# A change to a kernel

A Trainium2 kernel in raw Bass. Each change is traced through the code before it is run; then its result is given, and at the end why.

## The inputs

From the reference program:

~~~python
D_MODEL = 1024
BATCH = 1
SEQ = 512
DEPTH = 1
DEC_BATCH = 8
DEC_SEQ = 16
PAST_LEN = 512
CHUNK = 64
Q_BLOCK = 128
MIX_WIDTH = D_MODEL
SB_HEADS = 8
SB_HEAD_DIM = MIX_WIDTH // 2 // SB_HEADS
SB_WIDTH = SB_HEADS * SB_HEAD_DIM
MLA_HEADS = 8
MLA_NOPE_DIM = 64
MLA_ROPE_DIM = 32
MLA_V_DIM = (MIX_WIDTH - SB_WIDTH) // MLA_HEADS
MLA_WIDTH = MLA_HEADS * MLA_V_DIM
MLA_Q_RANK = 384
MLA_KV_RANK = 256
MLA_QK_DIM = MLA_NOPE_DIM + MLA_ROPE_DIM
MLA_SCALE = MLA_QK_DIM ** -0.5
ROPE_BASE = 10000.0
IN_SPLITS = (SB_WIDTH, 2 * SB_WIDTH, 3 * SB_WIDTH,
             3 * SB_WIDTH + MLA_Q_RANK, 3 * SB_WIDTH + MLA_Q_RANK + MLA_KV_RANK)
IN_WIDTH = 3 * SB_WIDTH + MLA_Q_RANK + MLA_KV_RANK + MLA_ROPE_DIM
PEER_HEADS = 8
PEER_N_KEYS = 128
PEER_N_EXPERTS = PEER_N_KEYS * PEER_N_KEYS
PEER_KEY_DIM = 256
PEER_HALF = PEER_KEY_DIM // 2
PEER_TOPK = 16
PEER_TOKEN_BLOCK = 256
ADA_SCALE = 0.5
NORM_EPS = 1e-6
kernel_name = 'sb_mla_peer_streaming_encoder_step'
def setup_inputs(seed: int = 0) -> dict:
    key = jax.random.key(seed)
    ks = iter(jax.random.split(key, 40))
    f32 = jnp.float32
    def nrm(shape, scale):
        return jax.random.normal(next(ks), shape, f32) * scale
    def gain(shape):
        return 1.0 + 0.02 * jax.random.normal(next(ks), shape, f32)
    L, D = DEPTH, D_MODEL
    return {
        'x_prompt': nrm((BATCH, SEQ, D), 1.0),
        'x_sample': nrm((DEC_BATCH, DEC_SEQ, D), 1.0),
        'c_prompt': nrm((BATCH, D), 1.0),
        'c_sample': nrm((DEC_BATCH, D), 1.0),
        'cache_sb_k': nrm((L, DEC_BATCH, PAST_LEN, SB_HEADS, SB_HEAD_DIM), 1.0),
        'cache_sb_v': nrm((L, DEC_BATCH, PAST_LEN, SB_HEADS, SB_HEAD_DIM), 1.0),
        'cache_mla_ckv': nrm((L, DEC_BATCH, PAST_LEN, MLA_KV_RANK), 1.0),
        'cache_mla_krope': nrm((L, DEC_BATCH, PAST_LEN, MLA_ROPE_DIM), 1.0),
        'w_ada': nrm((L, D, 6 * D), ADA_SCALE * D ** -0.5),
        'b_ada': nrm((L, 6 * D), 0.01),
        'g_mix_pre': gain((L, D)),
        'g_mix_post': gain((L, D)),
        'g_ffn_pre': gain((L, D)),
        'g_ffn_post': gain((L, D)),
        'w_in': nrm((L, D, IN_WIDTH), D ** -0.5),
        'g_q_lat': gain((L, MLA_Q_RANK)),
        'g_kv_lat': gain((L, MLA_KV_RANK)),
        'w_uq': nrm((L, MLA_Q_RANK, MLA_HEADS * MLA_QK_DIM), MLA_Q_RANK ** -0.5),
        'w_uk': nrm((L, MLA_KV_RANK, MLA_HEADS, MLA_NOPE_DIM), MLA_KV_RANK ** -0.5),
        'w_uv': nrm((L, MLA_KV_RANK, MLA_HEADS, MLA_V_DIM), MLA_KV_RANK ** -0.5),
        'g_sb_out': gain((L, SB_WIDTH)),
        'g_mla_out': gain((L, MLA_WIDTH)),
        'w_out': nrm((L, MIX_WIDTH, D), MIX_WIDTH ** -0.5),
        'w_peer_q': nrm((L, D, PEER_HEADS * PEER_KEY_DIM), D ** -0.5),
        'sub_keys_1': nrm((L, PEER_N_KEYS, PEER_HALF), PEER_HALF ** -0.5),
        'sub_keys_2': nrm((L, PEER_N_KEYS, PEER_HALF), PEER_HALF ** -0.5),
        'u_experts': nrm((L, PEER_N_EXPERTS, D), D ** -0.5),
        'v_experts': nrm((L, PEER_N_EXPERTS, D), 1.0),
    }
def setup_inputs(seed=0):
    import zlib
    import numpy as np
    out = dict(_drawn_inputs(seed))
    spreads = {}
    factors = {'g_ffn_post': 8.0, 'g_q_lat': 2.751}
    for name, (base, spread) in spreads.items():
        noise = np.random.default_rng([zlib.crc32(name.encode()), seed]).standard_normal(out[name].shape)
        drawn = base * np.exp(spread * noise) if base else spread * noise
        out[name] = jnp.asarray(drawn.astype(out[name].dtype))
    for name, factor in factors.items():
        out[name] = (out[name] * factor).astype(out[name].dtype)
    return out
~~~

## The kernel

This version passes the check below. Parts that the changes do not touch are left out, as marked.

~~~python
import math
from contextlib import ExitStack
import numpy as np
import concourse.bass as bass
from concourse import mybir
F32 = mybir.dt.float32
U32 = mybir.dt.uint32
BF16 = mybir.dt.bfloat16
F32R = mybir.dt.float32r
ALU = mybir.AluOpType
ACT = mybir.ActivationFunctionType
AX_X = mybir.AxisListType.X
P = 128
D = 1024
KD = D // P
# ... lines 16 to 20 left out
N = SEQ + NSEQ * STEP
# ... lines 22 to 24 left out
GT = 2
DT = NT - GT
DN = DT * P
CHUNK = 64
H = 8
HD = 64
# ... lines 31 to 35 left out
QK = HD + ROPE
LAT = QR + KVR + ROPE
INW = 3 * SBW + LAT
NKEYS = 128
TOPK = 16
# ... lines 41 to 49 left out
HI, LO = 0, 1
PASSES = ((HI, HI), (HI, LO), (LO, HI))
# ... lines 52 to 67 left out
def constant_table():
    t = np.zeros((P, NCONST), np.float32)
    def put(name, a):
        at, n = CCOL[name]
# ... lines 72 to 90 left out
class Step:
    def __init__(self, eng, sem, at=0):
        self.eng, self.sem, self.n = eng, sem, at
# ... lines 94 to 97 left out
    def wait(self, n=None):
        self.eng.wait_ge(self.sem, self.n if n is None else n)
def build(nc, A):
# ... lines 101 to 103 left out
    def sb(name, kb, shape, dt=F32):
        return nc.alloc_sbuf_tensor_at(name, shape, dt, offset=BASE + int(kb * KB))
    def run(phase):
        mine = {}
        def sem(name):
            if name not in mine:
                mine[name] = nc.alloc_semaphore(name)
            return mine[name]
        phase(nc, A, env | {"sem": sem, "env": env})
        nc.clear_and_free_semaphores(list(mine.values()))
        nc.all_engine_barrier()
    with ctx:
        PS = ctx.enter_context(nc.psum_tensor("PS", [P, 8, 512], F32))
        const = sb("const", 0, [P, NCONST])
        C = {k: const[:, a:a + n] for k, (a, n) in CCOL.items()}
        ident = C["ident"]
# ... lines 120 to 128 left out
        env = dict(locals())
# ... lines 130 to 133 left out
def phase_condition_and_project(nc, A, env):
    sb, sem, PS, ident = (env[k] for k in ("sb", "sem", "PS", "ident"))
# ... lines 136 to 140 left out
    win = [[sb(f"win_{'hl'[s]}{i}", 102 + 32 * i + 16 * s, [P, KD * SBW], F32R) for s in (HI, LO)] for i in range(2)]
# ... lines 142 to 180 left out
    with nc.Block() as block:
# ... lines 182 to 218 left out
        def _(act):
# ... lines 220 to 232 left out
            def normed(t):
                if t >= 2:
                    act.wait_ge(xT_psum, 2 * (t - 1))
                act.activation(xn[t % 2][:], x[:, t, :], ACT.Copy, scale=stat[:, 2, t:t + 1]).then_inc(xn_ready, 1)
            def upper(t):
                cols = slice(t * P, (t + 1) * P)
                act.wait_ge(hT_ready, 2 * (t + 1))
                act.activation(hin[HI][:, :, cols], hT[:, :, cols], ACT.Copy).then_inc(h_hi, 1)
            def keys(t):
# ... lines 242 to 245 left out
                act.activation(ktok[t % 2][:], PS[:, t % 2, :], ACT.Copy).then_inc(tok_ready[0], 1)
# ... lines 247 to 252 left out
            def upper_columns(g, i=0):
# ... lines 254 to 258 left out
                act.activation(win[g % 2][HI][:, half(g, i)], raw[:, half(g, i)], ACT.Copy).then_inc(w_hi, 1)
# ... lines 260 to 284 left out
            for t in range(NT):
                act.wait_ge(tok_psum[2], t + 1)
                act.activation(lat[:, t, 0:LAT // 2], PS[:, t % 2, 0:LAT // 2], ACT.Copy).then_inc(tok_ready[2], 1)
            upper_columns(4)
        @block.tensor
        def _(pe):
            pe.wait_ge(const_in, 16)
            pe.wait_ge(vec_in, 16 * len(VECTORS))
            pe.transpose(PS[:, 1, 0:NV], vrow[:], ident[0:NV, 0:NV]).then_inc(small_T, 1)
            pe.wait_ge(c_in, 32)
            pe.transpose(PS[:, 0, 0:NC_ * KD], crow[:], ident[0:NC_ * KD, 0:NC_ * KD]).then_inc(small_T, 1)
# ... lines 296 to 304 left out
            def turn(t):
                pe.wait_ge(xn_ready, t + 1)
                for b in range(2):
                    if t >= 2:
                        pe.wait_ge(hT_ready, 2 * (t - 2) + b + 1)
                    for j in range(4):
                        k = 4 * b + j
                        mm = pe.transpose(PS[:, 4 + 2 * (t % 2) + b, j * P:(j + 1) * P], xn[t % 2][:, k * P:(k + 1) * P], ident)
                    mm.then_inc(xT_psum, 1)
# ... lines 314 to 365 left out
        def _(dve):
# ... lines 367 to 377 left out
            dve.tensor_scalar(stat[:, 1, 0:NT], stat[:, 0, 0:NT], 1.0 / D, EPS, ALU.mult, ALU.add).then_inc(x_rstd, 1)
# ... lines 379 to 395 left out
            def lower(t):
                cols = slice(t * P, (t + 1) * P)
                dve.wait_ge(h_hi, t + 1)
                dve.tensor_tensor(hin[LO][:, :, cols], hT[:, :, cols], hin[HI][:, :, cols], ALU.subtract).then_inc(h_lo, 1)
# ... lines 400 to 439 left out
def phase_latents(nc, A, env):
    sb, sem, PS, C, ident = (env[k] for k in ("sb", "sem", "PS", "C", "ident"))
    vecT, stat, lat, junk, qT = (env[k] for k in ("vecT", "stat", "lat", "junk", "qT"))
    CQ, CK = QR // P, KVR // P
# ... lines 444 to 486 left out
    with nc.Block() as block:
# ... lines 488 to 512 left out
        def _(act):
# ... lines 514 to 521 left out
            for t in range(NT):
                act.activation(lat[:, t, nq:nkv], lat[:, t, nq:nkv], ACT.Copy, scale=stat[:, 5, t:t + 1]).then_inc(qn_ready, 1)
            def latent_columns(t):
# ... lines 525 to 528 left out
                if t < PT:
                    act.activation(kmT[HD:QK, :, t * P:(t + 1) * P], src.unsqueeze(1).broadcast_to((ROPE, H, P)), ACT.Copy).then_inc(kr_evac, 1)
                else:
                    act.activation(krT[:], PS[0:QK, 1, KVR:KVR + P], ACT.Copy).then_inc(kr_evac, 1)
            latent_columns(0)
            for t in range(NT):
# ... lines 535 to 537 left out
                act.activation(qtok[t % 2][:].rearrange("p (a b) -> p a b", a=2), PS[:, 2:4, 0:H * QK // 2], ACT.Copy).then_inc(up_ready, 1)
# ... lines 539 to 541 left out
                act.activation(qmT[:, 0:4, t * P:(t + 1) * P], PS[0:QK, 4, :].rearrange("p (h n) -> p h n", h=4), ACT.Copy).then_inc(qm_ready[0], 1)
            for i in range(0, NITEM, 2):
                act.wait_ge(item_psum[0], i // 2 + 1)
                act.activation(*item_target(i), ACT.Copy).then_inc(item_ready[0], 1)
        @block.tensor
        def _(pe):
            def latents(t):
# ... lines 549 to 561 left out
                pe.transpose(PS[0:QK, 1, KVR:KVR + P], krpad[:, t, :], ident).then_inc(cl_psum, 1)
# ... lines 563 to 615 left out
        def _(dve):
# ... lines 617 to 632 left out
            dve.sem_inc(kr_ready, 1)
# ... lines 634 to 643 left out
            for t in range(NT):
# ... lines 645 to 662 left out
                dve.sem_inc(rot_ready, 1)
# ... lines 664 to 668 left out
def phase_prompt_attention(nc, A, env):
    sb, sem, PS, C, ident = (env[k] for k in ("sb", "sem", "PS", "C", "ident"))
# ... lines 671 to 687 left out
    S = {n: sem("pa_" + n) for n in names}
# ... lines 689 to 693 left out
    with nc.Block() as block:
# ... lines 695 to 705 left out
        def _(act):
# ... lines 707 to 724 left out
            def transposed(r, dst, psum, done, used):
# ... lines 726 to 729 left out
                act.activation(dst[:, 0, 0:i + 1, :], PS[:, 4, 0:W(r)].rearrange("p (k n) -> p k n", n=P), ACT.Copy).then_inc(S[done], 1)
# ... lines 731 to 734 left out
            for r, (i, hp) in enumerate(ROUNDS):
# ... lines 736 to 741 left out
                act.activation(omT[:, hp, i * P:(i + 1) * P], PS[:, 7, 0:P], ACT.Copy).then_inc(S["om_out"], 1)
# ... lines 743 to 746 left out
        def _(pe):
# ... lines 748 to 755 left out
            def mla_scores(r):
# ... lines 757 to 763 left out
                mm.then_inc(S["s_psum"], 1)
# ... lines 765 to 808 left out
        def _(dve):
            def start(r):
                w = W(r)
                dve.wait_ge(S["s_psum"], r + 1)
# ... lines 813 to 839 left out
            for r, (i, hp) in enumerate(ROUNDS):
# ... lines 841 to 849 left out
                dve.tensor_tensor(t2[:, :, 0:w], PS[:, 0:2, 0:w], t2[:, :, 0:w], ALU.subtract).then_inc(S["logit"], 1)
# ... lines 851 to 866 left out
def phase_sample_attention(nc, A, env):
    sb, sem, PS, C, ident = (env[k] for k in ("sb", "sem", "PS", "C", "ident"))
    stat, qT, kT, qmT, ckvT, krT, qabsT, osT, omT = (env[k] for k in ("stat", "qT", "kT", "qmT", "ckvT", "krT", "qabsT", "osT", "omT"))
    KBLK, CQ, CK = PAST // P, SBW // P, KVR // P
# ... lines 871 to 892 left out
    S = {n: sem("sa_" + n) for n in names}
    IN = {n: [sem(f"sa_{n}{i}") for i in range(2)] for n in ("kc_in", "vc_in", "cc_in", "kr_in", "new_in")}
    turn = [S["turn0"], S["turn1"]]
# ... lines 896 to 901 left out
    def loop(eng, body):
        with eng.Fori(0, NSEQ // 2 - 1) as pair:
            body(pair, 0, True, True)
            body(pair, 1, True, True)
        body(NSEQ // 2 - 1, 0, True, False)
        body(NSEQ // 2 - 1, 1, False, False)
# ... lines 908 to 927 left out
    def evacuate_first(eng, copy, mine, i):
        for n in range(KV):
            if (i * KV + n) % 2 == mine:
                eng.wait_ge(S["turned"], i * KV + n + 1)
                copy(*cache_target(n, mine)).then_inc(turn[mine], 1)
    def evacuate(eng, copy, mine, pair, e, ns, caches):
        for n in ns:
            if parity(e, n, caches) == mine:
                eng.wait_ge(S["turned"], piece(pair, e, n, caches) + 1)
                copy(*(weight_target(n, mine) if n < OWN else cache_target(n - OWN, mine))).then_inc(turn[mine], 1)
    with nc.Block() as block:
        @block.sync
        def _(sp):
# ... lines 941 to 955 left out
            with sp.Fori(1, NSEQ // 2) as it:
                for e in range(2):
                    sp.wait_ge(S["turned"], it * (2 * PER) + ((e - 2) * PER + KV))
# ... lines 959 to 973 left out
        def _(act):
# ... lines 975 to 977 left out
            act.sem_inc(turn[0], 1)
            act.sem_inc(S["ol_out"], 1)
# ... lines 980 to 994 left out
            def body(pair, e, more, caches):
# ... lines 996 to 998 left out
                act.activation(olatT[:, :, :, bass.ds(b * STEP, STEP)],
                               PS[:, 7, 0:CK * P].rearrange("p (c h q) -> p c h q", c=CK, h=H), ACT.Copy).then_inc(S["ol_out"], 1)
# ... lines 1001 to 1017 left out
        def _(pe):
            def turn_piece(out, ins, bank, before):
                pe.wait_ge(turn[bank], before)
                for k, (o, i, idn) in enumerate(zip(out, ins, [ident] * len(ins))):
                    mm = pe.transpose(o, i, idn)
                mm.then_inc(S["turned"], 1)
            def cache_pieces(e, count, ns, bank_of, before):
                for n in ns:
                    bank = bank_of(n)
                    if n < CQ:
                        src, arrived, rows, width = kc[e], "kc_in", P, slice(n * P, (n + 1) * P)
                    elif n < CQ + CK:
                        src, arrived, rows, width = cc[e], "cc_in", P, slice((n - CQ) * P, (n - CQ + 1) * P)
                    else:
                        src, arrived, rows, width = kr[e], "kr_in", QK, slice(0, QK)
# ... lines 1033 to 1036 left out
            pe.wait_ge(turn[0], (KV + 1) // 2 + 1)
            pe.wait_ge(turn[1], KV // 2 + 1)
            def scores(b):
# ... lines 1040 to 1052 left out
                pe.matmul(s_new, qrot[:], wide(krT[:, bass.ds(b * STEP, STEP)]), start=False, stop=True).then_inc(S["s_psum"], 1)
            scores(0)
            cache_pieces(1, 16, range(KV), lambda n: (KV + n) % 2, lambda n: (KV + n) // 2 + 1)
            def body(pair, e, more, caches):
                b = pair * 2 + e
                for w, (src, need) in enumerate(((pr, "p_ready"), (t2, "a_ready"))):
# ... lines 1059 to 1067 left out
                    pe.wait_ge(turn[bank], before(pair, e, n, caches) + 1)
                    pe.wait_ge(turn[1 - bank], before(pair, e, n + 1, caches) + 1)
                    if w == 0:
                        pe.wait_ge(IN["new_in"][e], pair * 32 + 32)
# ... lines 1072 to 1077 left out
                    else:
                        pe.wait_ge(IN["vc_in"][e], pair * 16 + 16)
# ... lines 1080 to 1092 left out
            for h in range(H):
                rows = slice((h % 2) * HD, (h % 2 + 1) * HD)
# ... lines 1095 to 1099 left out
        def _(dve):
            def copy(dst, src):
                return dve.tensor_copy(dst, src)
            def queries(b):
                for j in range(2):
                    rows = slice(j * HD, (j + 1) * HD)
# ... lines 1106 to 1109 left out
                dve.tensor_copy(qabs[:].rearrange("p c (h q) -> p c h q", q=STEP), qabsT[:, :, :, bass.ds(b * STEP, STEP)]).then_inc(S["q_ready"], 1)
                dve.tensor_copy(qrot[:].rearrange("p (h q) -> p h q", q=STEP), qmT[:, :, new_cols(b)]).then_inc(S["q_ready"], 1)
            dve.sem_inc(turn[1], 1)
            dve.sem_inc(S["os_out"], 1)
# ... lines 1114 to 1116 left out
            def weights(b, weights_turned):
                dve.wait_ge(S["s_psum"], b + 1)
# ... lines 1119 to 1128 left out
                if weights_turned is not None:
                    dve.wait_ge(S["turned"], weights_turned)
                dve.tensor_tensor_scan(t2[:, ::-1], C["ones"][:, 0:1].broadcast_to((P, KEYS)), t1[:, ::-1], 0.0, ALU.mult, ALU.add).then_inc(S["tail"], 1)
                dve.wait_ge(S["tail"], b + 1)
                dve.tensor_tensor(t2[:], z, t2[:], ALU.subtract).then_inc(S["logit"], 1)
# ... lines 1134 to 1136 left out
            def body(pair, e, more, caches):
# ... lines 1138 to 1145 left out
                for j in range(2):
                    rows = slice(j * HD, (j + 1) * HD)
# ... lines 1148 to 1153 left out
def phase_merge(nc, A, env):
    sb, sem, PS, C, ident = (env[k] for k in ("sb", "sem", "PS", "C", "ident"))
# ... lines 1156 to 1170 left out
    S = {n: sem("mg_" + n) for n in names}
# ... lines 1172 to 1178 left out
    with nc.Block() as block:
# ... lines 1180 to 1194 left out
        def _(act):
            for g, (o, _) in enumerate(groups):
                act.activation(sq[:, g * CW:(g + 1) * CW, :], o[:], ACT.Square).then_inc(S["squared"], 1)
            for i in range(4):
                act.wait_ge(S["row_psum"], i + 1)
                act.activation((gmix, gffn)[i // 2][:, i % 2, :].rearrange("p (b n) -> p b n", b=2),
                               PS[:, 4:6, :] if i % 2 else PS[:, 6:8, :], ACT.Copy).then_inc(S["row_ready"], 1)
# ... lines 1202 to 1216 left out
            for t in range(NT):
# ... lines 1218 to 1222 left out
                act.activation(xn[t % 2][:], x[:, t, :], ACT.Copy, scale=stat[:, 5, t:t + 1]).then_inc(S["xn_ready"], 1)
# ... lines 1224 to 1226 left out
        def _(pe):
# ... lines 1228 to 1258 left out
            def turn(t):
                pe.wait_ge(S["xn_ready"], t + 1)
                if t == 0:
                    pe.wait_ge(S["row_ready"], 4)
                for b in range(2):
                    if t >= 2:
                        pe.wait_ge(S["h_ready"], 2 * (t - 2) + b + 1)
                    for j in range(4):
                        k = 4 * b + j
                        mm = pe.transpose(PS[:, 4 + 2 * (t % 2) + b, j * P:(j + 1) * P], xn[t % 2][:, k * P:(k + 1) * P], ident)
                    mm.then_inc(S["xT_psum"], 1)
# ... lines 1270 to 1286 left out
        def _(dve):
# ... lines 1288 to 1305 left out
            def factor(row, t, squared, var, sqrt, done):
                dve.wait_ge(S[squared], t + 1)
                dve.tensor_scalar(stat[:, row, t:t + 1], stat[:, row, t:t + 1], 1.0 / D, EPS, ALU.mult, ALU.add).then_inc(S[var], 1)
# ... lines 1309 to 1332 left out
def phase_keys(nc, A, env):
    sb, sem, PS, C, ident = (env[k] for k in ("sb", "sem", "PS", "C", "ident"))
# ... lines 1335 to 1338 left out
    SHORT = TOPK // 2
# ... lines 1340 to 1361 left out
    names = "sk_psum sk_ready q_ready s_psum s_ready topped ranked gate_exp gates sel_psum sel_ready0 sel_ready1 h_psum h_turned hot_ready hot_used picking picked step".split()
    S = {n: sem("pk_" + n) for n in names}
    S["q_psum"] = env["q_psum"]
    skey_raw = env["skey_raw"]
    with nc.Block() as block:
# ... lines 1367 to 1370 left out
        def _(pool):
# ... lines 1372 to 1375 left out
            for t in range(NT - 1):
                pool.wait_ge(S["hot_ready"], t + 1)
                sync(pool.tensor_tensor(hot[:], hot[:], topf[t % 2][:].unsqueeze(3).broadcast_to((P, NQ, TOPK, TOPK)), ALU.mult))
                src = hot
                for half in halves:
                    w = half.shape[2]
                    ins = pool.tensor_tensor(half[:], src[:, :, 0:w, :], src[:, :, w:2 * w, :], ALU.add)
                    if src is hot:
                        ins.then_inc(S["hot_used"], 1)
                        pool.wait_ge(S["hot_used"], t + 1)
# ... lines 1386 to 1395 left out
        def _(act):
            act.wait_ge(S["sk_psum"], 1)
            act.activation(skey[:].rearrange("p i n -> p (i n)"), PS[:, 7, 0:2 * P], ACT.Copy).then_inc(S["sk_ready"], 1)
            def queries(t, g):
                act.wait_ge(S["q_psum"], t * (NQ // 4) + g + 1)
                if t >= 2:
                    act.wait_ge(S["s_psum"], 4 * (t - 1))
                act.activation(qp[t % 2][:, 4 * g:4 * g + 4, :], PS[:, g % 2, :].rearrange("p (m n) -> p m n", m=4), ACT.Copy
                               ).then_inc(S["q_ready"], 1)
            for t in range(NT):
                queries(t, 0)
                for g in range(4):
# ... lines 1408 to 1411 left out
                    act.wait_ge(S["s_psum"], 4 * t + g + 1)
                    act.activation(sc[t % 2][:, 4 * g:4 * g + 4, :], PS[:, 2 + g, :].rearrange("p (m e) -> p m e", e=NKEYS),
                                   ACT.Copy).then_inc(S["s_ready"], 1)
            for n in range(2 * GT):
                t, b = divmod(n, 2)
                act.wait_ge(S["h_psum"], n + 1)
                act.activation(htok[:, t, b * 512:(b + 1) * 512], PS[:, b, :], ACT.Copy).then_inc(S["h_turned"], 1)
            act.wait_ge(S["ranked"], NT)
            act.activation(pick[:, :, 2, :], pick[:, :, 2, :], ACT.Exp).then_inc(S["gate_exp"], 1)
            for t in range(1, DT, 2):
                act.wait_ge(S["sel_psum"], t + 1)
                act.activation(sel[:, :, t * P:(t + 1) * P], PS[:, 7, 0:3 * P].rearrange("p (i n) -> p i n", i=3), ACT.Copy
                               ).then_inc(S["sel_ready1"], 1)
        @block.tensor
        def _(pe):
            pe.wait_ge(env["sk_in"], 32)
            for i in range(2):
                mm = pe.transpose(PS[:, 7, i * P:(i + 1) * P], skey_raw[:, i, :], ident)
# ... lines 1430 to 1442 left out
            for t in range(NT):
                queries(t, 0)
                for g in range(4):
# ... lines 1446 to 1455 left out
                    mm.then_inc(S["s_psum"], 1)
            pe.wait_ge(S["q_ready"], NT * (NQ // 4))
            for n in range(2 * GT):
# ... lines 1459 to 1461 left out
                for j in range(4):
                    mm = pe.transpose(PS[:, b, j * P:(j + 1) * P], hT[:, 4 * b + j, t * P:(t + 1) * P], ident)
                mm.then_inc(S["h_psum"], 1)
            pe.wait_ge(S["gates"], 1)
            for t in range(DT):
                if t >= 2:
                    pe.wait_ge(S[f"sel_ready{t % 2}"], t // 2)
                for i in range(3):
                    mm = pe.transpose(PS[:, 6 + t % 2, i * P:(i + 1) * P], pick[:, GT + t, i, :], ident)
                mm.then_inc(S["sel_psum"], 1)
        @block.vector
        def _(dve):
# ... lines 1474 to 1477 left out
            def top16(values, width, out, index, rows):
                spare = rest[:, 0:NQ * width].rearrange("p (m e) -> p m e", m=NQ)
                for m in rows:
                    step(dve.max(out[:, m, 0:8], values[:, m, :]))
                step.wait()
                for m in rows:
# ... lines 1484 to 1486 left out
                for m in rows:
                    step(dve.max(out[:, m, 8:16], spare[:, m, :]))
                step.wait()
                for m in rows:
# ... lines 1491 to 1493 left out
            for t in range(NT):
                for g in range(4):
                    dve.wait_ge(S["s_ready"], 4 * t + g + 1)
                    ins = top16(sc[t % 2], NKEYS, top, topi, range(4 * g, 4 * g + 4))
# ... lines 1498 to 1505 left out
                rows = cand[:, :, TOPK:TOPK + (SHORT - 1) * SHORT].rearrange("p h (a b) -> p h a b", b=SHORT)
                step(dve.tensor_tensor(rows, one[:, :, 1:SHORT].unsqueeze(3).broadcast_to((P, H, SHORT - 1, SHORT)),
# ... lines 1508 to 1516 left out
                dve.tensor_tensor(pick[:, t, 2, :].rearrange("p (h k) -> p h k", h=H), best[:], peak.unsqueeze(2).broadcast_to((P, H, TOPK)),
                                  ALU.subtract).then_inc(S["ranked"], 1)
# ... lines 1519 to 1525 left out
                sync(dve.tensor_tensor(work[:, 1, :], place[:], work[:, 1, :], ALU.subtract))
                sync(dve.tensor_scalar(rank[:, :, 1, :], by_head(work[:, 1, :]), 0.0, None, ALU.max))
                if t:
                    dve.wait_ge(S["hot_used"], t)
                if t == NT - 1:
                    dve.wait_ge(S["picked"], NT - 1)
                dve.tensor_tensor(hot[:], rank[:].rearrange("p h i k -> p (h i) k").unsqueeze(2).broadcast_to((P, NQ, TOPK, TOPK)),
                                  slot[:].unsqueeze(1).broadcast_to((P, NQ, TOPK, TOPK)), ALU.is_equal).then_inc(S["hot_ready"], 1)
            dve.wait_ge(S["hot_ready"], NT)
# ... lines 1535 to 1549 left out
            dve.tensor_tensor(gate, gate, totals.unsqueeze(3).broadcast_to((P, NT, H, TOPK)), ALU.mult).then_inc(S["gates"], 1)
            dve.wait_ge(S["gates"], 1)
            dve.tensor_copy(egate[:], pick[:, 0:GT, 2, :])
            number = work[:].rearrange("p i n -> p (i n)").rearrange("p (t n) -> p t n", t=GT)
            sync(dve.scalar_tensor_tensor(out=number, in0=pick[:, 0:GT, 0, :], scalar=float(NKEYS), in1=pick[:, 0:GT, 1, :],
# ... lines 1555 to 1559 left out
TB = 64
PARTS = 4
SLOTS = GT * H * TOPK
LAG = 2 * TOPK
AHEAD = 3
def gather_order():
    steps = [("u", k) for k in range(LAG)]
    for k in range(SLOTS):
        steps.append(("v", k))
        if k + LAG < SLOTS:
            steps.append(("u", k + LAG))
    return steps
def gather(pool, A, eidx, steps, rows, row_in, n):
    kind, k = steps[n]
    t, j = divmod(k, H * TOPK)
    slot = n % len(rows)
    pool.indirect_dma_start(out=rows[slot][:], out_offset=None, in_=A["u_experts" if kind == "u" else "v_experts"][0],
# ... lines 1577 to 1582 stand in the diff
    first = [sb(f"first{i}", 66 + 2 * i, [P, G, NKEYS]) for i in range(G)]
    second = [sb(f"second{i}", 74 + 2 * i, [P, G, NKEYS]) for i in range(G)]
    h = [sb("h_hi", 82, [P, KD, DN], F32R), sb("h_lo", 94, [P, KD, DN], F32R)]
    dense = hT[:, :, GT * P:N]
# ... lines 1587 to 1604 stand in the diff
                body(pair * (2 * PB) + i * G + (e * PB + g), g, e, i * (G * G) + g * G, pair * (2 * TB) + i * (G * G) + (e * TB + g * G),
                     last and g == G - 1)
        def block_of_tokens(pair, e, last):
            if edge:
                edge(pair, e)
            with eng.Fori(0, INNER - int(last)) as i:
                groups(pair, e, i, False)
            if last:
                groups(pair, e, INNER - 1, True)
        with eng.Fori(0, BLOCKS // 2 - 1) as pair:
# ... lines 1615 to 1621 stand in the diff
            for i in range(len(u)):
                sp.dma_start(u[i][:], A["u_experts"][0, i * P:(i + 1) * P, :]).then_inc(u_in, 16)
            sp.wait_ge(h_split, 2)
            for i in range(2):
                sp.dma_start(vraw[i][:], A["v_experts"][0, i * P:(i + 1) * P, :]).then_inc(v_in[i], 16)
            for b in range(BLOCKS - 1):
# ... lines 1628 to 1636 stand in the diff
            pool.tensor_copy(h[0][:], dense).then_inc(h_split, 1)
            pool.wait_ge(h_split, 1)
            pool.tensor_tensor(h[1][:], dense, h[0][:], ALU.subtract).then_inc(h_split, 1)
            pool.wait_ge(h_split, 2)
            for n in range(AHEAD):
                gather(pool, A, eidx, steps, rows, row_in, n)
        @block.vector
        def _(dve):
            def body(n, g, e, at, token, last):
                dve.wait_ge(S["hot_used"], n + 1)
                dve.tensor_tensor(first[g][:, 0:G - 1, :], C["iota"].unsqueeze(1).broadcast_to((P, G - 1, NKEYS)),
                                  sel[:, 0, bass.ds(token, G - 1)].unsqueeze(2).broadcast_to((P, G - 1, NKEYS)), ALU.is_equal
                                  ).then_inc(S["marked"], 1)
                col = bass.ds(token + (G - 1), 1)
                dve.tensor_scalar(first[g][:, G - 1, :], C["iota"], sel[:, 0, col], sel[:, 2, col], ALU.is_equal, ALU.mult)
# ... lines 1652 to 1658 stand in the diff
            def body(n, g, e, at, token, last):
                pe.wait_ge(S["hot_ready"], n + 1)
# ... lines 1661 to 1669 stand in the diff
            for e in range(2):
# ... lines 1671 to 1676 stand in the diff
                    ins = act.activation(first[g][:, j, :], first[g][:, j, :], ACT.Copy, scale=sel[:, 2, bass.ds(token + j, 1)])
                ins.then_inc(S["weighed"], 1)
            def body(n, g, e, at, token, last):
# ... lines 1680 to 1686 stand in the diff
def phase_experts(nc, A, env):
    sb, sem, PS, ident = (env[k] for k in ("sb", "sem", "PS", "ident"))
    x, h, u, gffn, stat = (env[k] for k in ("x", "h", "u", "gffn", "stat"))
    eidx, egate, htok, vraw, rows, v_in, row_in, steps = (env[k] for k in ("eidx", "egate", "htok", "vraw", "rows", "v_in", "row_in", "steps"))
    NCH = NEXP // P
    QUAD = 4
    NQUAD = NCH // QUAD
# ... lines 1694 to 1701 stand in the diff
    a = [[sb(f"a_{'hl'[s]}{i}", 170 + 3 * i + 1.5 * s, [P, DN], F32R) for s in (HI, LO)] for i in range(2)]
    R = len(rows)
    LATE = 5
    dots = sb("dots", 16.5, [P, GT, H * TOPK])
    y = [vacc[:, t, :] for t in range(GT)] + [sb(f"yo{i}", 106 + 4 * i, [P, D])[:] for i in range(DT)]
    junk = htok[:, 0, :]
    names = ("uT_psum uT_hi uT_lo s_psum gelu weighed a_hi a_lo v_hi v_lo f_psum f_sq f_var f_sqrt f_rstd scaled "
             "y_ready dotted dot_gelu weight summed").split()
    S = {n: sem("ex_" + n) for n in names}
    u_in = [sem(f"ex_u_in{i}") for i in range(UR)]
    g_in = [sem(f"ex_g_in{i}") for i in range(2)]
    y_out = sem("ex_y_out")
    y_dram = [A["y_p"][0, t * P:(t + 1) * P, :] for t in range(PT)] + [A["y_s"].rearrange("b q d -> (b q) d")]
    PER = len(steps) // NCH
    assert PER * NCH == len(steps)
    first_done = steps.index(("v", H * TOPK - 1)) // PER + 1
    gelu_in = {steps.index(("u", TOPK * g + TOPK - 1)) // PER + 1: g for g in range(SLOTS // TOPK)}
    def dense_result(t):
        return PS[:, 2 + 2 * (t - GT):4 + 2 * (t - GT), :]
    def result(t):
        return vacc[:, t, :].rearrange("p (b n) -> p b n", b=2) if t < GT else dense_result(t)
    def quads(eng, body):
        body(0, True, False)
        with eng.Fori(1, NQUAD - 1) as i:
            body(i, False, False)
        body(NQUAD - 1, False, True)
    with nc.Block() as block:
        @block.sync
        def _(sp):
            def body(i, first, last):
                for q in range(QUAD):
                    if not first:
                        sp.wait_ge(S["uT_psum"], i * (2 * QUAD) + 2 * (q + 1 - UR))
                        sp.dma_start(u[q][:], A["u_experts"][0, bass.ds(i * (QUAD * P) + q * P, P), :]).then_inc(u_in[q], 16)
                    if first and q == 0:
                        sp.wait_ge(env["gates_stored"][0], 16 * (BLK // 2 + 1))
# ... lines 1738 to 1743 stand in the diff
                    sp.dma_start(vraw[q % 2][:], A["v_experts"][0, bass.ds(i * (QUAD * P) + q * P, P), :]).then_inc(v_in[q % 2], 16)
            def gates(i, e, first):
                if first:
                    for part in env["gates_parts"][1:]:
                        sp.wait_ge(part, 16)
                else:
                    sp.wait_ge(S["weighed"], i * QUAD)
                sp.dma_start(gt[e][:], A["gates"][0:BLK, :, bass.ds(i * QUAD + QUAD, QUAD), :].rearrange("b p c n -> p b c n")
                             ).then_inc(g_in[e], 16)
            body(0, True, False)
            gates(0, 1, True)
            with sp.Fori(0, NQUAD // 2 - 1) as j:
                for e in range(2):
                    body(j * 2 + (e + 1), False, False)
                    gates(j * 2 + (e + 1), e, False)
            body(NQUAD - 1, False, True)
# ... lines 1760 to 1764 left out
        def _(pool):
            def fetch(n):
                if n == LATE:
                    for part in env["gates_parts"]:
                        pool.wait_ge(part, 16)
                if n >= R:
                    was, w = steps[n - R]
                    pool.wait_ge(S["dotted" if was == "u" else "summed"], w + 1)
                gather(pool, A, eidx, steps, rows, row_in, n)
            for n in range(AHEAD, R - PER):
                fetch(n)
            for q in range(NCH):
                for n in range(PER * q + R - PER, min(PER * (q + 1) + R - PER, len(steps))):
# ... lines 1778 to 1783 left out
                pool.tensor_tensor(act_by_block, act_by_block, gt[e][:, :, c, :], ALU.mult).then_inc(S["weighed"], 1)
        @block.scalar
        def _(act):
            def turned(q, b):
                act.wait_ge(S["uT_psum"], 2 * q + b + 1)
                act.activation(uT[q % 2][HI][:, 4 * b:4 * b + 4, :], PS[:, 0, :].rearrange("p (k n) -> p k n", k=4), ACT.Copy
                               ).then_inc(S["uT_hi"], 1)
            def activated(g):
                t, hd = divmod(g, H)
                act.wait_ge(S["dotted"], TOPK * (g + 1))
                cols = dots[:, t, hd * TOPK:(hd + 1) * TOPK]
                act.activation(cols, cols, ACT.Gelu).then_inc(S["dot_gelu"], 1)
            def squared(t):
                if t < GT:
                    act.wait_ge(S["summed"], (t + 1) * H * TOPK)
                else:
                    act.wait_ge(S["f_psum"], NCH)
                if t:
                    act.wait_ge(S["f_sq"], t)
                act.activation(junk.rearrange("p (b n) -> p b n", b=2), result(t), ACT.Square, accum_out=stat[:, 0, t:t + 1]
                               ).then_inc(S["f_sq"], 1)
# ... lines 1805 to 1813 stand in the diff
                if q == first_done + 1:
                    rooted(0)
                if q + 1 < NCH:
                    turned(q + 1, 0)
                if q in gelu_in:
                    activated(gelu_in[q])
                act.wait_ge(v_in[q % 2], 16 * (q // 2 + 1))
                if q >= 2:
                    act.wait_ge(S["f_psum"], q - 1)
                act.activation(v[q % 2][HI][:], vraw[q % 2][:], ACT.Copy).then_inc(S["v_hi"], 1)
                act.wait_ge(S["s_psum"], q + 1)
                if q >= 2:
                    act.wait_ge(S["a_lo"], q - 1)
                act.activation(gl[q % 2][:], PS[:, 1, 0:DN], ACT.Gelu).then_inc(S["gelu"], 1)
                if q + 1 < NCH:
                    turned(q + 1, 1)
                act.wait_ge(S["weighed"], q + 1)
                act.activation(a[q % 2][HI][:], gl[q % 2][:], ACT.Copy).then_inc(S["a_hi"], 1)
# ... lines 1832 to 1835 left out
        def _(pe):
            def turn(i, q, b, first, first_of_all=False):
                if b == 0 and not (first and q < UR):
                    pe.wait_ge(u_in[q % UR], i * 16 + 16 * (q // UR))
                if not first_of_all:
                    pe.wait_ge(S["uT_lo"], i * (2 * QUAD) + 2 * q + b)
                for j in range(4):
                    k = 4 * b + j
                    mm = pe.transpose(PS[:, 0, j * P:(j + 1) * P], u[q % UR][:, k * P:(k + 1) * P], ident)
                mm.then_inc(S["uT_psum"], 1)
            def hidden(i, q, fresh):
                if not fresh:
                    pe.wait_ge(S["gelu"], i * QUAD + q)
                for k in range(KD):
                    if k % (KD // 2) == 0:
                        pe.wait_ge(S["uT_lo"], i * (2 * QUAD) + 2 * q + 1 + k // (KD // 2))
                    for w, m in PASSES:
                        mm = pe.matmul(PS[:, 1, 0:DN], uT[q % 2][w][:, k, :], h[m][:, k, :],
                                       start=k == 0 and (w, m) == PASSES[0], stop=k == KD - 1 and (w, m) == PASSES[-1])
                mm.then_inc(S["s_psum"], 1)
            def outputs(i, q, fresh, final):
                pe.wait_ge(S["v_lo"], i * QUAD + q + 1)
                pe.wait_ge(S["a_lo"], i * QUAD + q + 1)
                for t in range(DT):
                    for w in (HI, LO):
                        for b in range(2):
                            for m in (HI, LO) if w == HI else (HI,):
                                mm = pe.matmul(PS[:, 2 + 2 * t + b, :], a[q % 2][w][:, t * P:(t + 1) * P], v[q % 2][m][:, b * 512:(b + 1) * 512],
# ... lines 1864 to 1883 stand in the diff
            def turned(q, b):
                dve.wait_ge(S["uT_hi"], 2 * q + b + 1)
                dve.tensor_tensor(uT[q % 2][LO][:, 4 * b:4 * b + 4, :], PS[:, 0, :].rearrange("p (k n) -> p k n", k=4),
                                  uT[q % 2][HI][:, 4 * b:4 * b + 4, :], ALU.subtract).then_inc(S["uT_lo"], 1)
            def gathered(n):
                kind, k = steps[n]
                t, j = divmod(k, H * TOPK)
                row = rows[n % R]
                if kind == "u":
                    dve.wait_ge(row_in[n % R], 16 * (n // R + 1))
                    dve.scalar_tensor_tensor(out=row[:], in0=row[:], scalar=1.0, in1=htok[:, t, :], op0=ALU.mult, op1=ALU.mult,
                                             accum_out=dots[:, t, j:j + 1]).then_inc(S["dotted"], 1)
                    return
                if k % TOPK == 0:
                    g = k // TOPK
                    head = slice(j, j + TOPK)
# ... lines 1900 to 1902 left out
                dve.wait_ge(row_in[n % R], 16 * (n // R + 1))
                if j == 0:
                    dve.tensor_scalar(vacc[:, t, :], row[:], egate[:, t, j:j + 1], None, ALU.mult).then_inc(S["summed"], 1)
                else:
                    dve.wait_ge(S["summed"], k)
                    dve.scalar_tensor_tensor(out=vacc[:, t, :], in0=row[:], scalar=egate[:, t, j:j + 1], in1=vacc[:, t, :],
                                             op0=ALU.mult, op1=ALU.add).then_inc(S["summed"], 1)
            def variance(t):
                dve.wait_ge(S["f_sq"], t + 1)
                dve.tensor_scalar(stat[:, 0, t:t + 1], stat[:, 0, t:t + 1], 1.0 / D, EPS, ALU.mult, ALU.add).then_inc(S["f_var"], 1)
            def finish(t):
                dve.wait_ge(S["f_sqrt"], t + 1)
                dve.reciprocal(stat[:, 1, t:t + 1], stat[:, 0, t:t + 1]).then_inc(S["f_rstd"], 1)
                dve.wait_ge(S["f_rstd"], t + 1)
                dve.scalar_tensor_tensor(out=y[t].rearrange("p (b n) -> p b n", b=2), in0=result(t), scalar=stat[:, 1, t:t + 1],
                                         in1=gffn[:, int(t >= PT), :].rearrange("p (b n) -> p b n", b=2),
# ... lines 1919 to 1926 stand in the diff
                gathered(PER * q)
                gathered(PER * q + 1)
                dve.wait_ge(S["v_hi"], q + 1)
                dve.tensor_tensor(v[q % 2][LO][:], vraw[q % 2][:], v[q % 2][HI][:], ALU.subtract).then_inc(S["v_lo"], 1)
                if q + 1 < NCH:
                    turned(q + 1, 1)
                gathered(PER * q + 2)
                gathered(PER * q + 3)
                dve.wait_ge(S["a_hi"], q + 1)
                dve.tensor_tensor(a[q % 2][LO][:], gl[q % 2][:], a[q % 2][HI][:], ALU.subtract).then_inc(S["a_lo"], 1)
                if q == first_done:
                    variance(0)
                if q == first_done + 1:
                    finish(0)
            for t in range(1, NT):
                variance(t)
# ... lines 1943 to 1946 left out
_OUTS = [("y_p", (1, SEQ, D)), ("y_s", (NSEQ, STEP, D)),
# ... lines 1948 to 1950 left out
def declare(nc, arrays):
    dram = {}
    for name in _INS + ["table"]:
        a = arrays[name]
        dram[name] = nc.dram_tensor(f"in_{name}", a.shape, mybir.dt.from_np(a.dtype), kind="ExternalInput").ap()
    for name, shape in _OUTS:
        dram[name] = nc.dram_tensor(f"out_{name}", shape, F32, kind="ExternalOutput").ap()
    dram["gates"] = nc.dram_tensor("gates", (N // TB, NKEYS, NKEYS, TB), F32).ap()
# ... lines 1959 to 1969 left out
~~~

## The check

Each version is built for the chip and then run in the instruction-level simulator with its race detector on. The run must end, and the outputs must be finite and agree with the reference within bounds. A version can fail by a data race, a semaphore race, a deadlock, NaN or inf, wrong values, a read of memory that it has not written, or a refusal by the build. The simulator fills memory that was never written with NaN and refuses most reads of bytes that still belong to an earlier tile. The race detector takes semaphore waits and drains, with what follows from them, as order. Queue order serves between TensorE's matmuls and transposes, except in the row-tile case below; on another engine it does not order a compute instruction's write after an earlier compute instruction's read, whatever the distance. It also counts as data races, when nothing orders them, two engines on one PSUM bank and 32-partition quadrant, reads included; two matmuls from different row tiles of one tiling mode into one bank and quadrant; and two Pool instructions in which different Q7 cores both read or both write the same 16 partitions, the cores being counted from each operand's start partition. A wait on an engine's compute instruction covers its earlier compute instructions. Most reads of SBUF or PSUM bytes last written under another tensor's name are refused, padding included.

## Change 1, to the kernel above

~~~diff
--- before.py
+++ after.py
@@ -1577,6 +1577,7 @@
                             in_offset=bass.IndirectOffsetOnAxis(ap=eidx[:, t, j:j + 1], axis=0)).then_inc(row_in[slot], 16)
 def phase_gates(nc, A, env):
     sb, sem, PS, C, sel = (env[k] for k in ("sb", "sem", "PS", "C", "sel"))
+    ident = env["ident"]
     hT = env["hT"]
     stage = [sb(f"stage{i}", 138 + 32 * i, [P, NKEYS, TB]) for i in range(2)]
     G = 4
@@ -1587,18 +1588,20 @@
     u = [sb(f"u{i}", 106 + 4 * i, [P, D]) for i in range(4)]
     vraw = [sb(f"vraw{i}", 46 + 4 * i, [P, D]) for i in range(2)]
     rows = [sb(f"rows{i}", at, [P, D]) for i, at in enumerate((54, 58, 62, 10, 203, 176, 180, 184, 188, 192, 196))]
+    uT = [[sb(f"uT_{'hl'[s]}{i}", (130, 146)[i] + 4 * s, [P, KD, P], F32R) for s in (HI, LO)] for i in range(2)]
     v_in = [nc.alloc_semaphore(f"v_in{i}") for i in range(2)]
     row_in = [nc.alloc_semaphore(f"row_in{i}") for i in range(len(rows))]
     parts = [nc.alloc_semaphore(f"gates_part{i}") for i in range(PARTS)]
     steps = gather_order()
     eidx = env["eidx"]
-    env["env"].update(h=h, u=u, vraw=vraw, rows=rows, v_in=v_in, row_in=row_in, steps=steps, gates_parts=parts)
+    env["env"].update(h=h, u=u, vraw=vraw, rows=rows, v_in=v_in, row_in=row_in, steps=steps, gates_parts=parts, uT=uT, stage=stage)
     h_split, u_in = sem("gt_h_split"), sem("gt_u_in")
-    S = {n: sem("gt_" + n) for n in "marked hot_ready weighed hot_used table_ready".split()}
+    S = {n: sem("gt_" + n) for n in "marked hot_ready weighed hot_used table_ready uT_psum uT_hi uT_lo hidden".split()}
     stored = [nc.alloc_semaphore(f"gates_stored{i}") for i in range(2)]
     env["env"].update(gates_stored=stored)
     BLOCKS, INNER = DN // TB, TB // (G * G)
     PB = INNER * G
+    LAST = BLOCKS // 2 - 1
     def loop(eng, body, edge=None):
         def groups(pair, e, i, last):
             for g in range(G):
@@ -1615,7 +1618,7 @@
             for e in range(2):
                 block_of_tokens(pair, e, False)
         for e in range(2):
-            block_of_tokens(BLOCKS // 2 - 1, e, e == 1)
+            block_of_tokens(LAST, e, e == 1)
     with nc.Block() as block:
         @block.sync
         def _(sp):
@@ -1628,9 +1631,8 @@
                 sp.wait_ge(S["table_ready"], (b + 1) * PB + G)
                 sp.dma_start(A["gates"][b], stage[b % 2][:]).then_inc(stored[b % 2], 16)
             sp.wait_ge(S["table_ready"], BLOCKS * PB + G)
-            for i in range(PARTS):
-                keys = slice(i * NKEYS // PARTS, (i + 1) * NKEYS // PARTS)
-                sp.dma_start(A["gates"][BLOCKS - 1, :, keys, :], stage[1][:, keys, :]).then_inc(parts[i], 16)
+            keys = slice(0, NKEYS // PARTS)
+            sp.dma_start(A["gates"][BLOCKS - 1, :, keys, :], stage[1][:, keys, :]).then_inc(parts[0], 16)
             sp.wait_ge(u_in, 16 * len(u))
         @block.gpsimd
         def _(pool):
@@ -1652,7 +1654,13 @@
                 dve.tensor_tensor(second[g][:], C["iota"].unsqueeze(1).broadcast_to((P, G, NKEYS)),
                                   sel[:, 1, bass.ds(token, G)].unsqueeze(2).broadcast_to((P, G, NKEYS)), ALU.is_equal
                                   ).then_inc(S["hot_ready"], 1)
-            loop(dve, body)
+            def edge(pair, e):
+                if e == 1 and pair is LAST:
+                    for b in range(2):
+                        dve.wait_ge(S["uT_hi"], b + 1)
+                        dve.tensor_tensor(uT[0][LO][:, 4 * b:4 * b + 4, :], PS[:, 2 + b, :].rearrange("p (k n) -> p k n", k=4),
+                                          uT[0][HI][:, 4 * b:4 * b + 4, :], ALU.subtract).then_inc(S["uT_lo"], 1)
+            loop(dve, body, edge)
         @block.tensor
         def _(pe):
             pe.sem_inc(S["hot_used"], G)
@@ -1661,9 +1669,25 @@
                 pe.wait_ge(S["weighed"], n + 1)
                 pe.wait_ge(S["table_ready"], n + 1)
                 for j in range(G):
-                    mm = pe.matmul(PS[:, g, j * NKEYS:(j + 1) * NKEYS], second[g][:, j, :], first[g][:, j, :], start=True, stop=True)
+                    mm = pe.matmul(PS[:, 4 + g, j * NKEYS:(j + 1) * NKEYS], second[g][:, j, :], first[g][:, j, :], start=True, stop=True)
                 mm.then_inc(S["hot_used"], 1)
-            loop(pe, body)
+            def edge(pair, e):
+                if e == 0 and pair is LAST:
+                    pe.wait_ge(u_in, 16 * len(u))
+                    for b in range(2):
+                        for j in range(4):
+                            k = 4 * b + j
+                            mm = pe.transpose(PS[:, 2 + b, j * P:(j + 1) * P], u[0][:, k * P:(k + 1) * P], ident)
+                        mm.then_inc(S["uT_psum"], 1)
+            loop(pe, body, edge)
+            pe.wait_ge(h_split, 2)
+            pe.wait_ge(S["uT_lo"], 2)
+            for k in range(KD):
+                for w, m in PASSES:
+                    mm = pe.matmul(PS[:, 1, 0:DN], uT[0][w][:, k, :], h[m][:, k, :],
+                                   start=k == 0 and (w, m) == PASSES[0], stop=k == KD - 1 and (w, m) == PASSES[-1])
+            mm.then_inc(S["hidden"], 1)
+            pe.wait_ge(S["hidden"], 1)
         @block.scalar
         def _(act):
             act.sem_inc(S["table_ready"], G)
@@ -1671,6 +1695,11 @@
                 act.sem_inc(stored[e], 16)
             def edge(pair, e):
                 act.wait_ge(stored[e], pair * 16 + 16)
+                if e == 1 and pair is LAST:
+                    for b in range(2):
+                        act.wait_ge(S["uT_psum"], b + 1)
+                        act.activation(uT[0][HI][:, 4 * b:4 * b + 4, :], PS[:, 2 + b, :].rearrange("p (k n) -> p k n", k=4), ACT.Copy
+                                       ).then_inc(S["uT_hi"], 1)
             def weigh(n, g, token):
                 act.wait_ge(S["marked"], n + 1)
                 for j in range(G - 1):
@@ -1680,7 +1709,7 @@
                 if not last:
                     weigh(n + 1, (g + 1) % G, token + G)
                 act.wait_ge(S["hot_used"], n + G + 1)
-                act.activation(stage[e][:, :, bass.ds(at, G)], PS[:, g, :].rearrange("p (n i) -> p i n", n=G),
+                act.activation(stage[e][:, :, bass.ds(at, G)], PS[:, 4 + g, :].rearrange("p (n i) -> p i n", n=G),
                                ACT.Copy).then_inc(S["table_ready"], 1)
             weigh(0, 0, 0)
             loop(act, body, edge)
@@ -1694,8 +1723,8 @@
     BLK = DN // TB
     UR = len(u)
     assert UR == QUAD
-    uT = [[sb(f"uT_{'hl'[s]}{i}", 138 + 8 * i + 4 * s, [P, KD, P], F32R) for s in (HI, LO)] for i in range(2)]
-    vacc = sb("vacc", 130, [P, GT, D])
+    uT, stage = env["uT"], env["stage"]
+    vacc = sb("vacc", 138, [P, GT, D])
     v = [[sb(f"v_{'hl'[s]}{i}", 66 + 8 * i + 4 * s, [P, D], F32R) for s in (HI, LO)] for i in range(2)]
     gt = [sb(f"gt{i}", 154 + 6 * i, [P, BLK, QUAD, TB]) for i in range(2)]
     gl = [sb(f"gl{i}", 166 + 1.5 * i, [P, DN]) for i in range(2)]
@@ -1738,6 +1767,9 @@
                         sp.wait_ge(env["gates_stored"][1], 16 * (BLK // 2))
                         sp.wait_ge(env["gates_parts"][0], 16)
                         sp.dma_start(gt[0][:], A["gates"][0:BLK, :, 0:QUAD, :].rearrange("b p c n -> p b c n")).then_inc(g_in[0], 16)
+                        for part in range(1, PARTS):
+                            keys = slice(part * NKEYS // PARTS, (part + 1) * NKEYS // PARTS)
+                            sp.dma_start(A["gates"][BLK - 1, :, keys, :], stage[1][:, keys, :]).then_inc(env["gates_parts"][part], 16)
                     if first and q < 2:
                         continue
                     sp.wait_ge(S["v_lo"], i * QUAD + q - 1)
@@ -1805,9 +1837,9 @@
             def rooted(t):
                 act.wait_ge(S["f_var"], t + 1)
                 act.activation(stat[:, 0, t:t + 1], stat[:, 0, t:t + 1], ACT.Sqrt).then_inc(S["f_sqrt"], 1)
+            act.sem_inc(S["uT_hi"], 2)
             act.wait_ge(env["gates_stored"][0], 16 * (BLK // 2 + 1))
-            turned(0, 0)
-            turned(0, 1)
+            act.wait_ge(env["gates_parts"][0], 16)
             for q in range(NCH):
                 if q == first_done:
                     squared(0)
@@ -1864,20 +1896,20 @@
                                                start=fresh and (w, m) == (HI, HI), stop=final and w == LO)
                 mm.then_inc(S["f_psum"], 1)
             def body(i, first, last):
-                if first:
-                    turn(0, 0, 0, True, True)
-                    turn(0, 0, 1, True)
                 for q in range(QUAD):
                     more = not (last and q == QUAD - 1)
                     if more:
                         turn(i, q + 1, 0, first)
-                    hidden(i, q, first and q == 0)
+                    if not (first and q == 0):
+                        hidden(i, q, False)
                     if more:
                         turn(i, q + 1, 1, first)
                     if not (first and q == 0):
                         outputs(i - 1 if q == 0 else i, (q - 1) % QUAD, first and q == 1, False)
                 if last:
                     outputs(i, QUAD - 1, False, True)
+            pe.sem_inc(S["uT_psum"], 2)
+            pe.sem_inc(S["s_psum"], 1)
             quads(pe, body)
         @block.vector
         def _(dve):
@@ -1919,8 +1951,7 @@
                                          op0=ALU.mult, op1=ALU.mult).then_inc(S["scaled"], 1)
                 dve.wait_ge(S["scaled"], t + 1)
                 dve.tensor_tensor(y[t], y[t], x[:, t, :], ALU.add).then_inc(S["y_ready"], 1)
-            turned(0, 0)
-            turned(0, 1)
+            dve.sem_inc(S["uT_lo"], 2)
             for q in range(NCH):
                 if q + 1 < NCH:
                     turned(q + 1, 0)
~~~

### Trace

1. Hunks in order.
- Adds `ident`.
- Adds `uT`: set 0 at 130 and 134 KiB, set 1 at 146 and 150. Exports `uT` and `stage`. Adds semaphores `uT_psum uT_hi uT_lo hidden` and the name `LAST`.
- SP in the gates phase now stores only part 0 of the last block.
- DVE gets an `edge`: it waits on `uT_hi`, reads banks 2 and 3, and writes `uT[0][LO]`.
- PE moves the table from banks 0-3 to 4-7, transposes `u[0]` in an edge, and runs the first hidden product into bank 1 at the end.
- ACT gets an addition to its edge: it waits on `uT_psum` and writes `uT[0][HI]`. Its evacuation reads banks 4-7.
- In experts, `uT` and `stage` come from env and `vacc` moves to 138.
- SP in experts stores parts 1-3.
- The first `turned` and `hidden` calls are replaced by `sem_inc` on ACT, PE and DVE.

2. Constants. N = 640, NT = 5, DT = 3, DN = 384. BLOCKS = 384/64 = 6, G = 4, INNER = 64/16 = 4, PB = 16, LAST = 2. Group numbers are `pair*32 + i*4 + (e*16 + g)`. Block 4 (pair 2, e 0) holds n = 64..79, and block 5 (pair 2, e 1) holds n = 80..95. `pair is LAST` is true only in the two unrolled calls, because `Fori` hands over a loop value.

3. Space and overlap in the gates phase. Each uT tile is 8*128*4 = 4096 bytes, so set 0 fills 130..138. `stage0` is 138..170, `u` is 106..122 and `h` is 82..106. Nothing printed in this phase meets 130..138. Set 1 at 146..154 lies under stage0 but is not touched in this phase. Where `sel`, `hT` and `htok` lie is left out.

4. Does PE's edge ever pass? It runs before body 64 and waits for `u_in` 64. SP issues four loads of +16 at its start, so the wait is met. Eight transposes of fp32 `u[0]` go to banks 2 and 3, and `uT_psum` reaches 2. The table uses banks 4..7, so no evacuation meets them.

5. Bank sharing in the edge trio. ACT reads bank 2+b after `uT_psum` b+1, and DVE reads it after `uT_hi` b+1. With ACT on bank 3 and DVE on bank 2 the banks differ, which respects the collision rule on the Trainium skill's PSUM page.

6. Can all three engines reach that exchange? The queue positions matter.
- DVE's `edge(LAST, 1)` stands after its body 79 and before its body 80. It starts with `dve.wait_ge(S["uT_hi"], b + 1)`, so it needs 1.
- The only increment of `uT_hi` in this phase is ACT's in `edge(LAST, 1)`, which stands after ACT's body 79.
- ACT's body runs one group ahead: `if not last: weigh(n + 1, (g + 1) % G, token + G)`, and `weigh` begins `act.wait_ge(S["marked"], n + 1)`.

7. Values at the boundary. The first trip is `weigh(0, 0, 0)`, which waits for marked 1, given by DVE body 0. ACT body 0 weighs group 1 and waits for marked 2, given by DVE body 1. A middle trip, ACT body 40, weighs 41 and waits for 42, given by DVE body 41. ACT body 79 is block 4's i = 3, g = 3. Its `last` is false, since `last and g == G - 1` has `last` = (e == 1) = false. So it calls `weigh(80, 0, ...)` and waits for marked 81.

8. Who can give the 81st mark? Each DVE body increments `marked` once, on the `tensor_tensor` into `first[g]`; the other two instructions of the body do not, as `second` increments `hot_ready`. No `sem_inc` on `marked` is printed: DVE opens directly with `def body`, and ACT seeds only `table_ready` and `stored`. After DVE body 79 the count is 80. The 81st comes from DVE body 80, behind DVE's edge. That edge waits for `uT_hi` 1, which ACT's edge gives, and ACT's edge is behind ACT's body 79, which waits for marked 81. The cycle is closed. No slack can open it, since each engine's stream is sequential and both waits are unconditional.

9. Would other engines break it? PE finishes group 79 once it is weighed, then stops at group 80 on `hot_ready`. SP waits for `table_ready` of the last groups of block 4; group 79 is never evacuated because ACT is stuck before it. None of them increments `marked` or `uT_hi`.

10. Remaining places, experts phase. Stage1 parts 1-3 are bytes 178..202 KiB (part 0 is 32*64*4 = 8 KiB, 170..178). The `a` tiles cover 170..176, inside part 0, and ACT waits for `gates_parts[0]`. Row 5 at 176 waits for all parts through `LATE`. Earlier rows 3 and 4, at 10 and 203, miss stage1.

11. Moved `vacc` at 138..146, `uT[1]` at 146..154 and `gl` at 166 lie under stage0. ACT waits for `gates_stored[0]` 64 (seed 16 + three blocks of 16), and DVE follows it through `uT_hi` 3 and `v_hi`. The seeds agree too: `turn(0,1,0)` wants `uT_lo` 2, ACT `turned(1,0)` wants `uT_psum` 3, and `gelu` wants `s_psum` 1. `hidden(0,1)` waits for `gelu` 1 before it overwrites bank 1. SP stores parts 1-3 before `gates(0, 1, True)` waits on them, so no cycle arises there.

12. Weighing. Nothing printed before group 79 races or reads unwritten bytes, and the operands are of kinds already used on those engines. The wait cycle between ACT's look-ahead `weigh(80)` and DVE's edge is met on every schedule in the gates phase, before the experts phase begins. The forecast is that the run stops with ACT waiting for `marked` 81 and DVE waiting for `uT_hi` 1.

Verdict before the run: it deadlocks (chance of passing: 3 in 100).

### Result

The version deadlocked.

~~~text
DeadlockException: Deadlock detected!
simulate(): machine quiescent with 7 timeline(s) still parked — deadlock:
  Core 0: DVE waits for ACT, ACT waits for DVE.
  The program has branches, so an instruction said to be still to come may never run.
  Core 0: DVE is stuck at I-7787 (TensorTensor, kernel.py:1661): gt_uT_hi (Sem125) is 0 and must be >= 1. ACT I-8669 (Activation, kernel.py:1701) would add 1, but comes 12 instructions after I-16247, where ACT is stuck; 1 more instruction would add to it.
  Core 0: ACT is stuck at I-16247 (FusedRegOps, just before kernel.py:1706): gt_marked (Sem119) is 80 and must be >= 81. DVE I-7800 (TensorTensor, kernel.py:1649) would add 1, but comes 6 instructions after I-7787, where DVE is stuck; 7 more instructions would add to it.
  Core 0: SP is stuck at I-7351 (DMACopy, kernel.py:1632): gt_table_ready (Sem123) is 83 and must be >= 84. ACT I-8564 (Activation, kernel.py:1712) adds 1 on each pass of its loop, and ACT is stuck in that loop at I-16247; 11 more instructions would add to it.
  Core 0: PL is stuck at I-8849 (EventSemaphore, just before kernel.py:113): barrier_Pool_Activation_PE_DVE_SP_gather (Sem96) is 0 and must be >= 4. SP I-8846 (Drain, just after kernel.py:1635) would add 1, but comes 3 instructions after I-7351, where SP is stuck; 15 more instructions would add to it.
  ... the rest is left out
~~~

## Trying a fix

Step 8 found this cycle: DVE I-7787 lacks `gt_uT_hi` 1, while ACT I-16247, parked at `gt_marked` 80 of 81, precedes ACT I-8669. ACT's copies must precede look-ahead `weigh(80)`; placing them in `edge(LAST, 0)` leaves DVE's half where it stands.

~~~diff
--- before.py
+++ after.py
@@ -1696,5 +1696,5 @@
             def edge(pair, e):
                 act.wait_ge(stored[e], pair * 16 + 16)
-                if e == 1 and pair is LAST:
+                if e == 0 and pair is LAST:
                     for b in range(2):
                         act.wait_ge(S["uT_psum"], b + 1)
~~~

ACT's copies now follow its body 63 and need only PE's edge, which stands after PE body 63. That body needs `weighed` 64, `table_ready` 64 and `hot_ready` 64, all given without ACT's edge. DVE then finds `uT_hi` 2 before its body 80. Banks 2 and 3 stay clear of the table, and no space is added. The remaining risk is the experts phase, unreached so far, and left-out tiles near 130 KiB. Chance of passing: 85 in 100.

The patched version passed the check.

The pass confirms that the cycle is gone and that the experts phase, not reached before, passes in the simulator; the patched version was not run on a chip. The patch cures the fault and keeps every part of the change. It gives up the block of groups that lay between PE's transposes and ACT's copies. No other printed edge needs the same move. ACT's copies had to precede `weigh(80)` only because the try kept DVE's half before its body 80; by the printed waits, DVE's half placed after that body would open the cycle too, which was not run. No hunk was tested alone.

## Why change 1 failed

The deciding rule comes from the code and the message: two in-order streams with unconditional waits on each other's later increments. Before the change DVE ran `loop(dve, body)` with no edge, and ACT's edge waited only on `stored`, which SP's stores raise, so ACT's look-ahead found its marks. A chip would likely hang on the same waits; not run.

The trace in hindsight. The verdict before the run was right, and so was the try's forecast. Steps 6 to 8 decided it. Step 9's claim that group 79 is never evacuated agrees with 83 on `gt_table_ready`: seed 4 plus 79 evacuations. Step 3 left the places of `sel`, `hT` and `htok` open, since their lines are left out. The experts phase that steps 10 and 11 read was not reached by the failing run; the patched version keeps those lines and passes in the simulator.

To carry over. When work is inserted at a block boundary on several engines, check whether one engine's loop body already looks ahead into the next block: a consumer's wait placed before that block's first body must not need an increment that the producer issues only after a look-ahead that itself waits on that body.
